# A change to a kernel

A Trainium2 kernel in raw Bass. Each change is traced through the code before it is run; then its result is given, and at the end why.

## The inputs

From the reference program:

~~~python
D_MODEL = 1024
BATCH = 1
SEQ = 512
DEPTH = 2
MEM_LEN = 256
N_MIXERS = 2
N_A = (DEPTH + N_MIXERS - 1) // N_MIXERS
N_B = DEPTH // N_MIXERS
ROPE_THETA = 10000.0
NORM_EPS = 1e-6
DA_HEADS = D_MODEL // 128
DA_QK_DIM = 64
DA_V_DIM = 2 * DA_QK_DIM
DA_Q_BLOCK = 128
DB_PAIRS = ((128, 1), (512, 4), (2048, 16))
DB_SLOTS = 8
DB_HEAD_DIM = 128
DB_Q_BLOCK = 64
XA_HEADS = 4
XA_HEAD_DIM = D_MODEL // XA_HEADS
D_FF = 4 * D_MODEL
kernel_name = 'hybrid_diff_dilated_encoder'
_drawn_inputs = setup_inputs
def setup_inputs(seed: int = 0) -> dict:
    key = jax.random.key(seed)
    ks = jax.random.split(key, 24)
    def gain(k, shape):
        return 1.0 + 0.05 * jax.random.normal(k, shape, jnp.float32)
    def weight(k, shape, fan_in):
        return jax.random.normal(k, shape, jnp.float32) * (fan_in ** -0.5)
    D = D_MODEL
    da_w = DA_HEADS * DA_V_DIM
    db_w = len(DB_PAIRS) * DB_SLOTS * DB_HEAD_DIM
    xa_w = XA_HEADS * XA_HEAD_DIM
    x = jax.random.normal(ks[0], (BATCH, SEQ, D), jnp.float32)
    mem = jax.random.normal(ks[1], (BATCH, MEM_LEN, D), jnp.float32)
    positions = (jnp.arange(SEQ, dtype=jnp.int32)[None, :]
                 + jax.random.randint(ks[2], (BATCH, 1), 0, 1024, dtype=jnp.int32))
    return {
        'x': x,
        'mem': mem,
        'positions': positions,
        'mix_pre_g': gain(ks[3], (DEPTH, D)),
        'mix_post_g': gain(ks[4], (DEPTH, D)),
        'da_w_qkv': weight(ks[5], (N_A, D, 3 * da_w), D),
        'da_lambda': 0.1 * jax.random.normal(ks[6], (N_A, 4, DA_QK_DIM), jnp.float32),
        'da_subln_g': gain(ks[7], (N_A, DA_V_DIM)),
        'da_w_o': weight(ks[8], (N_A, da_w, D), da_w),
        'db_w_qkv': weight(ks[9], (N_B, D, 3 * db_w), D),
        'db_w_o': weight(ks[10], (N_B, DB_SLOTS * DB_HEAD_DIM, D), DB_SLOTS * DB_HEAD_DIM),
        'xa_pre_g': gain(ks[11], (DEPTH, D)),
        'mem_g': gain(ks[12], (DEPTH, D)),
        'xa_wq': weight(ks[13], (DEPTH, D, xa_w), D),
        'xa_wkv': weight(ks[14], (DEPTH, D, 2 * xa_w), D),
        'xa_wo': weight(ks[15], (DEPTH, xa_w, D), xa_w),
        'xa_post_g': gain(ks[16], (DEPTH, D)),
        'ffn_pre_g': gain(ks[17], (DEPTH, D)),
        'w_up': weight(ks[18], (DEPTH, D, D_FF), D),
        'w_down': weight(ks[19], (DEPTH, D_FF, D), D_FF),
        'ffn_post_g': gain(ks[20], (DEPTH, D)),
    }
def setup_inputs(seed=0):
    import zlib
    import numpy as np
    out = dict(_drawn_inputs(seed))
    spreads = {}
    factors = {}
    for name, (base, spread) in spreads.items():
        noise = np.random.default_rng([zlib.crc32(name.encode()), seed]).standard_normal(out[name].shape)
        drawn = base * np.exp(spread * noise) if base else spread * noise
        out[name] = __import__('jax').numpy.asarray(drawn.astype(out[name].dtype))
    for name, factor in factors.items():
        out[name] = (out[name] * factor).astype(out[name].dtype)
    return out
~~~

## The kernel

This version passes the check below. Parts that the changes do not touch are left out, as marked.

~~~python
import math
from contextlib import ExitStack
import numpy as np
import concourse.bass as bass
from concourse import mybir
D = 1024
S = 512
MEM = 256
P = 128
KT = D // P
NB = 512
EPS = 1e-6
THETA = 10000.0
DA_HEADS, DA_DQ = 8, 64
LAMBDA_INIT = 0.8 - 0.6 * math.exp(-0.3 * 0)
GROUPS, DB_DH = 3, 128
HALF = 4
DIL = 4
RADIUS = 64
XA_HEADS, XA_DH = 4, 256
XB = XA_DH // P
FF = 4 * D
CHUNKS = FF // D
# ... lines 24 to 28 left out
    for at, dh in ((0, DA_DQ), (2, DB_DH)):
# ... lines 30 to 42 left out
def numbered(names, sizes):
    at, n = {}, 0
    for name, size in zip(names, sizes):
        at[name] = n
        n += size
    return at, n
UNITS, TOTAL_UNITS = numbered(
    ["qkv0", "o0", "kv0", "xq0", "xo0", "ff0", "qkv1a", "qkv1b", "o1", "kv1", "xq1", "xo1", "ff1"],
    [6, 2, 4, 2, 2, 4 * CHUNKS, 3 * GROUPS, 3 * GROUPS, 2, 4, 2, 2, 4 * CHUNKS])
SPLIT_NAMES = ["pre0", "o0", "mem0", "xpre0", "xo0", "fpre0", "ff0", "pre1", "o1", "mem1", "xpre1", "xo1",
               "fpre1", "ff1"]
SPLITS, _ = numbered(SPLIT_NAMES, [KT * CHUNKS if n.startswith("ff") else KT for n in SPLIT_NAMES])
STAGED_NAMES = [n for n in SPLIT_NAMES if n not in ("o0", "xo0", "o1", "xo1")]
STAGED, _ = numbered(STAGED_NAMES, [KT * CHUNKS if n.startswith("ff") else KT for n in STAGED_NAMES])
STAT_NAMES = ["pre0", "mem0", "mix0", "xpre0", "xa0", "fpre0", "ff0",
              "pre1", "mem1", "mix1", "xpre1", "xa1", "fpre1", "ff1"]
# ... lines 59 to 66 stand in the diff
    return before + (POOLED[name] - 1 if k is None else k)
def stat_bank(name):
    return 4 * (STAT_BEFORE[name] % 2) + 3
def banks_out(u, m, ii=0, nb=4):
    return ii * 4 + (4 * (u // 2) + (m + 1) * (4 // nb))
def residue(ap, r):
    return ap.rearrange("p (l r) -> p r l", r=DIL)[:, r]
def build(nc, x, mem, positions, gains, consts, lam, subln_g, da_w_qkv, da_w_o, db_w_qkv, db_w_o,
# ... lines 75 to 78 left out
    AX = mybir.AxisListType
    def tiles(w):
        return w.rearrange("(r a p) (n c) -> r n p a c", a=2, p=P, c=NB)
    with ExitStack() as ctx:
        def sb(name, shape, dt=f32, scope=ctx):
            return scope.enter_context(nc.sbuf_tensor(name, shape, dt))
        def sem(name):
            return ctx.enter_context(nc.semaphore(name))
        x_sb = sb("x_sb", [P, KT, S])
        y_sb = sb("y_sb", [P, KT, S])
        act_hi = sb("act_hi", [P, KT, S], f32r)
        act_lo = sb("act_lo", [P, KT, S], f32r)
# ... lines 91 to 93 left out
        cos_sb = sb("cos_sb", [P, 1, S])
        sin_sb = sb("sin_sb", [P, 1, S])
        posf = sb("posf", [P, S])
        mask = sb("mask", [P, DIL, S + 2 * P], bf16)
        stage = sb("stage", [P, 2, S])
        half = sb("half", [P, 2, S])
        rstd = sb("rstd", [P, S])
# ... lines 101 to 103 left out
        lam_w = sb("lam_w", [P, 8])
# ... lines 105 to 110 left out
        small = sb("small", [P, 2, 8])
# ... lines 112 to 129 left out
        with ExitStack() as scope:
            xq = sb("xq", [P, KT, S], scope=scope)
# ... lines 132 to 134 left out
            mem_hi = sb("mem_hi", [P, KT, MEM], f32r, scope=scope)
            mem_lo = sb("mem_lo", [P, KT, MEM], f32r, scope=scope)
# ... lines 137 to 140 left out
        ps = ctx.enter_context(nc.psum_tensor("ps", [P, 8, NB], f32))
# ... lines 142 to 146 left out
        bank_out = [sem("bank_out0"), sem("bank_out1")]
# ... lines 148 to 158 left out
        rope_done = sem("rope_done")
# ... lines 160 to 166 left out
        tables_scaled = sem("tables_scaled")
        x_loaded = [sem(f"x_loaded{j}") for j in range(KT // 2)]
# ... lines 169 to 208 left out
        att_d = Attention("diff", DA_HEADS, S // P)
        att_l = [Attention(f"dil{h}", HALF, S // P + 2, wide=True) for h in range(2)]
        att_x = [Attention(f"cross{i}", XA_HEADS, MEM // P, narrow=True) for i in range(2)]
# ... lines 212 to 216 left out
        def _(sp):
# ... lines 218 to 236 left out
            def after_attention(layer, att):
# ... lines 238 to 250 left out
                up, down = tiles(w_up[layer]), tiles(w_down[layer])
# ... lines 252 to 278 left out
        def _(pool):
# ... lines 280 to 320 left out
            for n in range(16):
                u = UNITS["qkv0"] + n // 4
                dst = (q0 if n < 8 else k0)[:, n % 8:n % 8 + 1, :]
# ... lines 324 to 359 left out
        def _(act):
            def heads_of(g, ii=0):
                act.wait_ge(raw_loaded[g % 4], ii * 32 + 16 * (g // 4 + 1))
                if g >= 2:
                    v, j = divmod(g - 2, 4)
                    if j < 3:
                        act.wait_ge(pair_used, ii * 6 + (3 * v + j + 1))
                    else:
                        act.wait_ge(bank_done, ii * 8 + 4 * (v + 1))
                nc.scalar.activation(w_hi[:, g % 2], raw[:, g % 4], ACT.Copy).then_inc(w_hi_ready, 1)
            def unit(u, bank=None, ii=0, nb=4, between=None):
                for m in range(4):
                    if m < 2:
                        heads_of(4 * u + 2 + m, ii)
                        if between:
                            between(m)
                for m in range(4):
                    if m % 2 == 0 and u + 1 < TOTAL_UNITS:
                        heads_of(4 * u + 4 + m // 2, ii)
                    if bank and m < nb:
                        bank(m)
                    if between and m % 2 == 1:
                        between(2 + m // 2)
            def copies(u, dst, nb=4, width=NB, scale=None, squares_at=None, between=None):
                def bank(m):
                    src = ps[:, 4 * (u % 2) + m, 0:width]
                    act.wait_ge(bank_done, 4 * u + (m + 1) * (4 // nb))
                    if squares_at is not None:
                        nc.scalar.activation(sq[:, squares_at + m, 0:width], src, ACT.Square).then_inc(sq_ready, 1)
                    nc.scalar.activation(dst(m), src, ACT.Copy, scale=scale(m) if scale else 1.0
                                         ).then_inc(bank_out[u % 2], 4 // nb)
                unit(u, bank, nb=nb, between=between)
            def root(name, width=S):
                n = STATS[name]
                act.wait_ge(stat_done, n + 1)
                nc.scalar.activation(rstd[:, 0:width], ps[:, stat_bank(name), 0:width], ACT.Ln,
                                     bias=eps[:, 0:1], scale=1.0 / D).then_inc(ln_done, 1)
                act.wait_ge(ln_done, n + 1)
                nc.scalar.activation(rstd[:, 0:width], rstd[:, 0:width], ACT.Exp,
                                     scale=-0.5).then_inc(rstd_ready, 1)
# ... lines 400 to 408 stand in the diff
            def post_norm(post):
                return lambda k: act.wait_ge(x_ready, KT * post + k + 1)
            def copy_columns(first_unit, n):
# ... lines 412 to 415 left out
            def sines(layer):
                act.wait_ge(angles, 2 * layer + 1)
                s = C_SIGN1 if layer else C_SIGN0
                nc.scalar.activation(sin_sb[:, 0, :], y_sb[:, 2, :], ACT.Sin, scale=cst[:, s:s + 1]).then_inc(tables, 1)
                act.wait_ge(angles, 2 * layer + 2)
                nc.scalar.activation(cos_sb[:, 0, :], y_sb[:, 3, :], ACT.Sin).then_inc(tables, 1)
                nc.scalar.preload_act_table_set("natural_log_exp_and_others")
            def attention(a, exp, *events):
                for t in range(a.n + max(e[0] for e in events) + 1):
                    if t < a.n:
                        act.wait_ge(a.taken, t + 1)
                        if t > a.lag:
                            act.wait_ge(a.turned, t - a.lag)
                        exp(a, t)
                    if a.lag <= t < a.n + a.lag:
                        n = t - a.lag
                        act.wait_ge(a.turned, n + 1)
                        if n >= 2:
                            act.wait_ge(a.weighed, n - 1)
                        nc.scalar.activation(a.p[:, n % 2, 0:a.blocks * P], a.turned_all(n),
                                             ACT.Copy).then_inc(a.pT, 1)
                    for after, event in events:
                        h, off = divmod(t - after, a.steps)
                        if off == 0 and 1 <= h <= a.heads:
                            event(a, h - 1)
# ... lines 441 to 456 stand in the diff
            def by_column(ap):
                return ap.rearrange("p (r l) -> p r l", r=DIL)
            def dilated_to_y(a, h):
# ... lines 460 to 466 left out
            def first_half_split(k):
                def event(a, h):
                    if h == 0:
                        act.wait_ge(att_l[0].o_out, k + 1)
                        nc.scalar.activation(act_hi[:, k, :], y_sb[:, k, :], ACT.Copy).then_inc(hi_ready, 1)
                return event
            def diff_out(a, h):
# ... lines 474 to 476 left out
                nc.scalar.activation(stage[:, h % 2, :], ps[:, 6 + h % 2, :], ACT.Square).then_inc(sub_sq, 1)
                nc.scalar.activation(y_sb[:, h, :], ps[:, 6 + h % 2, :], ACT.Copy).then_inc(a.o_out, 1)
            def diff_root(a, h):
# ... lines 480 to 482 left out
                nc.scalar.activation(half[:, h % 2, :], ps[:, 5, :], ACT.Ln, bias=eps[:, 0:1],
                                     scale=1.0 / P).then_inc(sub_ln, 1)
                act.wait_ge(sub_ln, h + 1)
                nc.scalar.activation(half[:, h % 2, :], half[:, h % 2, :], ACT.Exp,
                                     scale=-0.5).then_inc(sub_rstd, 1)
            def diff_head(a, h):
                act.wait_ge(sub_y, h + 1)
                nc.scalar.activation(act_hi[:, h, :], y_sb[:, h, :], ACT.Copy).then_inc(hi_ready, 1)
            def head_split(a, h):
                act.wait_ge(a.weighed, a.steps * (h + 1))
                for b in range(XB):
                    nc.scalar.activation(act_hi[:, XB * h + b, :], ps[:, 6 + b, :], ACT.Copy).then_inc(hi_ready, 1)
            nc.scalar.preload_act_table_set("natural_log_exp_and_others")
# ... lines 496 to 502 stand in the diff
                        sines(layer)
                    if j == 1 and layer == 0:
                        act.wait_ge(lam_sums, 2)
                        nc.scalar.activation(lam_w[:, 2:4], lam_w[:, 0:2], ACT.Exp).then_inc(lam_exp, 1)
# ... lines 507 to 513 left out
            for n in range(2):
                copies(u + 4 + n, lambda m, n=n: v0[:, m, n * NB:(n + 1) * NB],
                       scale=lambda m: rstd_cols[:, m:m + 1])
            attention(att_d, exp_diff, (2, diff_out), (5, diff_root), (7, diff_head))
            for layer in range(2):
                if layer == 1:
                    for h in range(2):
                        u = UNITS["qkv1a" if h == 0 else "qkv1b"]
                        unit(u, lambda m: root("pre1") if m == 0 and h == 0 else None,
                             between=tables_between(1) if h == 0 else None)
# ... lines 524 to 530 left out
                        for g in range(GROUPS):
                            copies(u + g, lambda m, g=g: v1[:, g, m, :],
                                   scale=lambda m, g=g: rstd_cols[:, m + (DIL if g else 0):][:, 0:1])
# ... lines 534 to 546 left out
                def mem_heads(j):
                    for k in (2 * j, 2 * j + 1):
                        staged_head(f"mem{layer}", k, mem_hi, MEM)
                copies(u, lambda m: y_sb[:, m, :], squares_at=0, between=mem_squares)
                copies(u + 1, lambda m: y_sb[:, 4 + m, :], squares_at=4, between=mem_heads)
                root(f"mix{layer}")
# ... lines 553 to 566 stand in the diff
                for n in range(2):
# ... lines 568 to 574 stand in the diff
                        n = 4 * up + m
                        act.wait_ge(bank_out[(u + up) % 2], banks_out(u + up, m, c * 2))
                        act.wait_ge(hi_ready, c * KT + (split + n - 1))
                        act.wait_ge(lo_ready, c * KT + (split + n - 1))
# ... lines 579 to 595 left out
                def y_squares(j):
                    for k in (2 * j, 2 * j + 1):
                        act.wait_ge(bank_out[(v + 2 + k // 4) % 2], banks_out(v + 2 + k // 4, k % 4))
                        nc.scalar.activation(sq[:, k, :], y_sb[:, k, :], ACT.Square).then_inc(sq_ready, 1)
                unit(v + 3, between=y_squares)
# ... lines 601 to 607 stand in the diff
            def step(ins):
                nonlocal steps
                steps += 1
                ins.then_inc(dve_step, 1)
                dve.wait_ge(dve_step, steps)
            def rests_of(g, ii=0):
                dve.wait_ge(w_hi_ready, ii * 8 + (g + 1))
                nc.vector.tensor_tensor(w_lo[:, g % 2], raw[:, g % 4], w_hi[:, g % 2].bitcast(f32),
                                        ALU.subtract).then_inc(w_lo_ready, 1)
            def unit(u, bank=None, ii=0, between=None, done=2, ahead=2):
                for j in range(2):
                    if 2 + j >= done:
                        rests_of(4 * u + 2 + j, ii)
                    if between:
                        between(j)
                for m in range(4):
                    if m % 2 == 0 and u + 1 < TOTAL_UNITS:
                        rests_of(4 * u + 4 + m // 2, ii)
                    if m == 3 and ahead == 3:
                        rests_of(4 * u + 6, ii)
                    if bank:
# ... lines 629 to 638 stand in the diff
                    if n0 + m >= 2:
                        dve.wait_ge(rope_done, ii * 8 + (n0 + m - 1))
                    for at in range(0, P, swap):
                        to = at ^ swap
                        last = nc.vector.tensor_tensor(half[to:to + swap, m % 2:m % 2 + 1, :],
                                                       src[at:at + swap], sin_sb[at:at + swap], ALU.mult)
                    last.then_inc(bank_out[u % 2], 1)
                unit(u, bank, ii, **kw)
            def rest(name, k, dst_lo, hi, source):
                dve.wait_ge(hi_ready, SPLITS[name] + k + 1)
# ... lines 649 to 654 left out
            def mem_tile(layer, i):
                name = f"mem{layer}"
                if i < KT:
                    stage_free(name, i)
                    nc.vector.scalar_tensor_tensor(stage[:, i % 2, 0:MEM], mem_sb[:, i, :], gcol(layer, "mem_g", i),
                                                   rstd[:, 0:MEM], ALU.mult, ALU.mult).then_inc(staged, 1)
# ... lines 661 to 690 stand in the diff
                step(nc.vector.tensor_scalar(angle, posf[:, :], cst[:, inv:inv + 1], None, ALU.mult))
                step(nc.vector.tensor_scalar(turns, angle, 1.0 / (2 * math.pi), None, ALU.mult))
                step(nc.vector.tensor_scalar(turns, turns, 12582912.0, None, ALU.add))
# ... lines 694 to 699 left out
                nc.vector.tensor_scalar(y_sb[:, 3, :], turns, -1.0, math.pi / 2, ALU.mult, ALU.add).then_inc(angles, 1)
            def attention(a, take, probs, *events):
                mids = 0
                def mid(ins):
                    nonlocal mids
                    mids += 1
                    ins.then_inc(a.mid, 1)
                    dve.wait_ge(a.mid, mids)
                for t in range(a.n + max([1] + [e[0] for e in events]) + 1):
                    if t < a.n:
                        dve.wait_ge(a.scores, t + 1)
                        take(a, t, mid)
                    if 1 <= t <= a.n:
                        probs(a, t - 1, mid)
                    for after, event in events:
# ... lines 715 to 737 stand in the diff
                e = a.e[:, t % (a.lag + 1), 0:a.blocks * P]
                nc.vector.tensor_scalar(e, e, small[:, t % 2, 6:7], None, ALU.mult).then_inc(a.probs, 1)
            def probs_diff(a, t, mid):
                s = small[:, t % 2]
# ... lines 742 to 754 stand in the diff
            for i in range(3, KT + 2):
                renew0(i)
            def angles_between(layer):
                def between(j):
                    if j != 0:
                        return
                    if layer == 0:
                        prepare()
                    reduced_angles(layer)
                return between
            def prepare():
# ... lines 766 to 772 left out
                for n in range(2):
                    nc.vector.tensor_reduce(lam_w[:, n:n + 1], lam_sb[:, 2 * n, :], AX.X, ALU.add).then_inc(lam_sums, 1)
                dve.wait_ge(constants, 4)
                step(nc.vector.tensor_reduce(phase4[:, :], ident[:, :].rearrange("p (a b) -> p b a", b=DIL), AX.X, ALU.add))
# ... lines 777 to 786 stand in the diff
            dve.wait_ge(lam_exp, 1)
            step(nc.vector.tensor_tensor(lam_w[:, 4:5], lam_w[:, 3:4], lam_w[:, 2:3], ALU.subtract))
            step(nc.vector.tensor_scalar(lam_w[:, 5:6], lam_w[:, 4:5], -LAMBDA_INIT, None, ALU.add))
            def diff_scale(h):
                dve.wait_ge(sub_rstd, h + 1)
                nc.vector.scalar_tensor_tensor(y_sb[:, h, :], y_sb[:, h, :], subg[:, 1:2], half[:, h % 2, :],
# ... lines 793 to 799 stand in the diff
                k = HALF + h
                rest("o1", k, by_token(act_lo[:, k, :]), by_token(act_hi[:, k, :]),
                     ps[:, 6 + h % 2, :].rearrange("p (r l) -> p r l", r=DIL))
# ... lines 803 to 807 left out
            for layer in range(2):
                if layer == 1:
                    for h in range(2):
                        u = UNITS["qkv1a" if h == 0 else "qkv1b"]
                        n0 = 16 + 8 * GROUPS * h
                        def rope(kind, g, ii, **kw):
# ... lines 814 to 820 stand in the diff
                            rope(1, bass.ds(g, 1), g)
                            rope(2, bass.ds(g + 1, 1), g)
                        rope(2 * GROUPS - 1, slice(GROUPS - 1, GROUPS), 0)
# ... lines 824 to 832 left out
                def mem_rests(j):
                    if j == 0:
                        dve.wait_ge(rstd_ready, STATS[f"mem{layer}"] + 1)
                        mem_tile(layer, 0)
                    for i in (2 * j + 1, 2 * j + 2):
                        mem_tile(layer, i)
                unit(u)
# ... lines 840 to 866 stand in the diff
                        n = 4 * up + m
                        dve.wait_ge(bank_done, c * 16 + (4 * (u + up) + m + 1))
                        dve.wait_ge(staged, c * KT + (first + n - 1))
                        nc.vector.scalar_tensor_tensor(half[:, n % 2, :], ps[:, 4 * ((u + up) % 2) + m, :], 0.0,
                                                       rstd[:, :], ALU.max, ALU.mult
                                                       ).then_inc(bank_out[(u + up) % 2], 1)
# ... lines 873 to 875 left out
                def square_rest(n, c):
                    dve.wait_ge(hi_ready, c * KT + (split + n + 1))
                    nc.vector.tensor_tensor(ff_lo[:, n, :], stage[:, n % 2, :], ff_hi[:, n, :].bitcast(f32),
                                            ALU.subtract).then_inc(lo_ready, 1)
                def share_of(down, c):
                    v = u + 2 + down
                    def bank(m):
                        tile = y_sb[:, 4 * down + m, :]
                        dve.wait_ge(bank_done, c * 16 + (4 * v + m + 1))
                        dve.wait_ge(bank_out[v % 2], banks_out(v - 2, m, c * 2))
                        nc.vector.tensor_tensor(tile, ps[:, 4 * (v % 2) + m, :], tile,
                                                ALU.add).then_inc(bank_out[v % 2], 1)
                    return bank
                def first_bank(m):
                    if m == 0:
                        dve.wait_ge(rstd_ready, STATS[f"fpre{layer}"] + 1)
# ... lines 892 to 901 left out
                unit(u + 4 * c + 1, relus_of(1, c))
                square_rest(KT - 1, c)
                unit(u + 4 * c + 2, share_of(0, c))
# ... lines 905 to 911 stand in the diff
            def unit(u, hi, lo, split, ii=0, split_ii=0, tokens=None, nb=4, width=NB, last_bank=None, before=None):
                s = 4 * (u % 2)
                if u >= 2:
                    pe.wait_ge(bank_out[u % 2], ii * 4 + 4 * (u // 2))
                for j in range(4):
                    if j == 3 and before:
                        before()
                    pe.wait_ge(w_lo_ready, ii * 8 + (4 * u + j + 1))
                    for a in range(2):
                        k = 2 * j + a
                        pe.wait_ge(lo_ready, split_ii * KT + (split + k + 1))
                        for m in range(nb):
                            if last_bank and k == 0 and m == 3:
                                last_bank()
                            wh, wl = w_hi[:, j % 2, a], w_lo[:, j % 2, a]
                            if tokens is None:
                                c = slice(m * P, (m + 1) * P)
                                passes = ((wl[:, c], hi[:, k]), (wh[:, c], lo[:, k]), (wh[:, c], hi[:, k]))
                            else:
                                th, tl = tokens(hi[:, k], m), tokens(lo[:, k], m)
                                passes = ((tl, wh), (th, wl), (th, wh))
                            for n, (left, right) in enumerate(passes):
                                last = nc.tensor.matmul(ps[:, s + m, 0:width], left, right,
                                                        start=(k == 0 and n == 0), stop=(k == KT - 1 and n == 2))
                            if k == KT - 1:
                                last.then_inc(bank_done, 4 // nb)
                    if j < 3:
                        last.then_inc(pair_used, 1)
            def natural(ap, m):
                return ap[:, m * P:(m + 1) * P]
            def statistic(name, part=None, squares=sq):
                v, width = STAT_BEFORE[name], squares.shape[-1]
                bank = ps[:, stat_bank(name), 0:width]
                if part != 1:
                    if v >= 2:
                        pe.wait_ge(bank_out[v % 2], 4 * (v // 2))
                    pe.wait_ge(sq_summed, summed(name))
                    last = nc.tensor.matmul(bank, ones[:, :], squares[:, 0, :], start=True, stop=(part is None))
                if part == 1:
                    for k in range(4, KT):
                        pe.wait_ge(sq_ready, KT * STATS[name] + k + 1)
                        last = nc.tensor.matmul(bank, ones[:, :], squares[:, k, :], start=False, stop=(k == KT - 1))
                if part != 0:
                    last.then_inc(stat_done, 1)
            def sums_read(name):
                return lambda: pe.wait_ge(ln_done, STATS[name] + 1)
# ... lines 958 to 966 left out
            def attention(a, scores, scores_read, per_step, weigh, o_free, head_stat=None):
                for t in range(a.n + a.lag + 3):
                    if t < a.n:
                        if t >= a.depth:
                            pe.wait_ge(scores_read, per_step * (t - a.depth + 1))
                        scores(t // a.steps, t % a.steps, t).then_inc(a.scores, 1)
                    if a.lag <= t < a.n + a.lag:
                        n = t - a.lag
                        pe.wait_ge(a.probs, n + 1)
                        copied = n if a.single else n - 1
                        if copied > 0:
                            pe.wait_ge(a.pT, copied)
                        for b in range(a.blocks):
                            last = nc.tensor.transpose(a.turn_banks(n, b),
                                                       a.e[:, n % (a.lag + 1), b * P:(b + 1) * P], ident[:, :])
                        last.then_inc(a.turned, 1)
                    if a.lag < t <= a.n + a.lag:
                        n = t - a.lag - 1
                        pe.wait_ge(a.pT, n + 1)
                        if n % a.steps == 0:
                            o_free(n // a.steps)
                        weigh(n // a.steps, n % a.steps, n).then_inc(a.weighed, 1)
                    h, off = divmod(t - 4, a.steps)
                    if head_stat and off == 0 and 1 <= h <= a.heads:
                        head_stat(h - 1)
# ... lines 992 to 995 left out
                return o_free
            def p_of(a, n, b):
                return a.p[:, n % 2, b * P:(b + 1) * P]
# ... lines 999 to 1006 stand in the diff
                unit(u + 4 + n, act_hi, act_lo, SPLITS["pre0"], tokens=natural, last_bank=read if n == 0 else None)
            pe.wait_ge(rope_done, 16)
            for n in range(2):
                pe.wait_ge(bank_out[(u + 4 + n) % 2], banks_out(u + 4 + n, 3))
# ... lines 1011 to 1027 left out
            attention(att_d, scores_diff, att_d.exps, 2, weigh_diff, o_read(att_d), head_stat)
            pe.wait_ge(att_d.o_out, DA_HEADS)
            for layer in range(2):
                if layer == 1:
# ... lines 1032 to 1039 stand in the diff
                        unit(u + 2 * GROUPS - 1, act_hi, act_lo, split)
                        read = columns(u + 2 * GROUPS, 2) if h == 0 else None
                        for g in range(GROUPS):
                            unit(u + 2 * GROUPS + g, act_hi, act_lo, split, tokens=natural if g == 0 else residue,
                                 last_bank=read if g == 0 else None)
                        pe.wait_ge(rope_done, 16 + 8 * GROUPS * (h + 1))
                        for g in range(GROUPS):
                            v = u + 2 * GROUPS + g
                            pe.wait_ge(bank_out[v % 2], banks_out(v, 3))
# ... lines 1049 to 1066 left out
                        else:
                            def o_split(head):
                                if head >= 2:
                                    pe.wait_ge(lo_ready, SPLITS["o1"] + HALF + head - 1)
                            attention(att_l[h], scores_dilated, att_l[h].taken, 1, weigh_dilated, o_split)
                o = UNITS[f"o{layer}"]
                split = SPLITS[f"o{layer}"]
# ... lines 1074 to 1077 left out
                statistic(f"mix{layer}", 1)
                u = UNITS[f"kv{layer}"]
                split = SPLITS[f"mem{layer}"]
# ... lines 1081 to 1091 stand in the diff
                def scores_cross(h, s, t):
                    v, m = divmod(XB * h + XB - 1, 4)
                    pe.wait_ge(bank_out[(u + v) % 2], banks_out(u + v, m))
# ... lines 1095 to 1105 left out
                def split_read(h):
                    if h >= 1:
                        pe.wait_ge(lo_ready, SPLITS[f"xo{layer}"] + XB * h)
# ... lines 1109 to 1111 left out
                unit(u, act_hi, act_lo, SPLITS[f"xo{layer}"])
                unit(u + 1, act_hi, act_lo, SPLITS[f"xo{layer}"], before=lambda: statistic(f"xa{layer}", 0))
                statistic(f"xa{layer}", 1)
# ... lines 1115 to 1121 stand in the diff
                    unit(u + 3, *down, c * 2, split_ii=c)
                    unit(u + 4, *up, c * 2)
                c = CHUNKS - 1
# ... lines 1125 to 1158 left out
~~~

## The check

Each version is built for the chip and then run in the instruction-level simulator with its race detector on. The run must end, and the outputs must be finite and agree with the reference within bounds. A version can fail by a data race, a semaphore race, a deadlock, NaN or inf, wrong values, a read of memory that it has not written, or a refusal by the build. The simulator fills memory that was never written with NaN and refuses most reads of bytes that still belong to an earlier tile.

## Change 1, to the kernel above

~~~diff
--- before.py
+++ after.py
@@ -59,8 +59,10 @@
 STATS, _ = numbered(STAT_NAMES, [1] * len(STAT_NAMES))
 STAT_BEFORE = {"pre0": UNITS["qkv0"] + 1, "ff0": UNITS["qkv1a"], "pre1": UNITS["qkv1a"] + 1, "ff1": TOTAL_UNITS}
 for _l in "01":
-    STAT_BEFORE.update({"mem" + _l: UNITS["o" + _l] + 1, "mix" + _l: UNITS["kv" + _l], "xpre" + _l: UNITS["xq" + _l],
+    STAT_BEFORE.update({"mem" + _l: UNITS["o" + _l] + 1, "mix" + _l: UNITS["kv" + _l], "xpre" + _l: UNITS["xq" + _l] + 1,
                         "xa" + _l: UNITS["ff" + _l], "fpre" + _l: UNITS["ff" + _l] + 1})
+PLAN = [(0, None), (1, None), (2, None), (None, 0), (3, None), (None, 1), (4, None), (None, 2), (5, None),
+        (None, 3), (6, None), (None, 4), (7, None), (None, 5), (None, 6), (None, 7), (None, 8)]
 POOLED = {n: 4 if n[:2] in ("mi", "xa", "ff") else KT for n in STAT_NAMES}
 def summed(name, k=None):
     before = sum(POOLED[n] - 1 for n in STAT_NAMES[:STATS[name]])
@@ -400,9 +402,8 @@
             def staged_head(name, k, dst, width=S):
                 act.wait_ge(staged, STAGED[name] + k + 1)
                 nc.scalar.activation(dst[:, k, :], stage[:, k % 2, 0:width], ACT.Copy).then_inc(hi_ready, 1)
-            def renew(name, i, x_new, slack=1):
-                if slack <= i < KT + slack:
-                    k = i - slack
+            def renew(name, k, x_new):
+                if k is not None and 0 <= k < KT:
                     x_new(k)
                     nc.scalar.activation(sq[:, k, :], x_sb[:, k, :], ACT.Square).then_inc(sq_ready, 1)
                     staged_head(name, k, act_hi)
@@ -441,16 +442,16 @@
             def exp_diff(a, t):
                 for c in range(2):
                     nc.scalar.activation(a.e[:, t % (a.lag + 1), c * S:(c + 1) * S], ps[:, a.score_bank(t) + c, :], ACT.Exp,
-                                         bias=small[:, t % 2, 2 + c:3 + c], scale=DA_DQ ** -0.5,
+                                         bias=small[:, t % 2, 2 + c:3 + c],
                                          accum_out=small[:, t % 2, 4 + c:5 + c]).then_inc(a.exps, 1)
             def exp_cross(a, t):
                 nc.scalar.activation(a.e[:, t % (a.lag + 1), 0:MEM], ps[:, a.score_bank(t), 0:MEM], ACT.Exp,
-                                     bias=small[:, t % 2, 2:3], scale=XA_DH ** -0.5,
+                                     bias=small[:, t % 2, 2:3],
                                      accum_out=small[:, t % 2, 4:5]).then_inc(a.exps, 1)
             def exp_dilated(a, t):
                 w = a.blocks * P
                 nc.scalar.activation(a.e[:, t % 3, 0:w], a.e[:, t % 3, 0:w], ACT.Exp,
-                                     bias=small[:, t % 2, 2:3],
+                                     bias=small[:, t % 2, 2:3], scale=-1.0,
                                      accum_out=small[:, t % 2, 4:5]).then_inc(a.exps, 1)
             def by_token(ap):
                 return ap.rearrange("p (l r) -> p r l", r=DIL)
@@ -496,7 +497,7 @@
             heads_of(0)
             heads_of(1)
             for i in range(KT + 2):
-                renew("pre0", i, lambda k: act.wait_ge(x_loaded[k // 2], 16))
+                renew("pre0", i - 1, lambda k: act.wait_ge(x_loaded[k // 2], 16))
             def tables_between(layer):
                 def between(j):
                     if j == 1:
@@ -553,14 +554,13 @@
                 u = UNITS[f"kv{layer}"]
                 for n in range(4):
                     def between(j, n=n):
-                        renew(f"xpre{layer}", 4 * n + j, post_norm(3 * layer), 2)
+                        renew(f"xpre{layer}", PLAN[4 * n + j][1], post_norm(3 * layer))
                     if n < 2:
                         copies(u + n, lambda m, n=n: xv[:, m, n * NB:(n + 1) * NB], nb=2, between=between)
                     else:
                         copies(u + n, lambda m, n=n: xk[:, 4 * (n - 2) + m, :], width=MEM, between=between)
                 u = UNITS[f"xq{layer}"]
-                root(f"xpre{layer}")
-                unit(u)
+                unit(u, lambda m: root(f"xpre{layer}") if m == 0 else None)
                 unit(u + 1)
                 attention(att_x[layer], exp_cross, (3, head_split))
                 u = UNITS[f"xo{layer}"]
@@ -568,7 +568,7 @@
                     copies(u + n, lambda m, n=n: y_sb[:, 4 * n + m, :], squares_at=4 * n)
                 root(f"xa{layer}")
                 for i in range(KT + 2):
-                    renew(f"fpre{layer}", i, post_norm(3 * layer + 1))
+                    renew(f"fpre{layer}", i - 1, post_norm(3 * layer + 1))
                 u, first, split = UNITS[f"ff{layer}"], STAGED[f"ff{layer}"], SPLITS[f"ff{layer}"]
                 def squares_of(up, c):
                     def bank(m):
@@ -601,7 +601,7 @@
                 root(f"ff{layer}")
                 if layer == 0:
                     for i in range(KT + 2):
-                        renew("pre1", i, post_norm(2))
+                        renew("pre1", i - 1, post_norm(2))
         @block.vector
         def _(dve):
             steps = 0
@@ -629,10 +629,10 @@
                         bank(m)
                     if between and m % 2 == 1:
                         between(2 + m // 2)
-            def rope_banks(u, dst, n0, swap, ii=0, layer=None, **kw):
+            def rope_banks(u, dst, n0, swap, ii=0, scaling=None, **kw):
                 def bank(m):
-                    if layer is not None and m == 0:
-                        scale_tables(layer)
+                    if m == 0 and scaling:
+                        scaling()
                     src = ps[:, 4 * (u % 2) + m:4 * (u % 2) + m + 1, :]
                     dve.wait_ge(bank_done, ii * 8 + (4 * u + m + 1))
                     nc.vector.tensor_tensor(dst(m), src, cos_sb[:, :, :], ALU.mult)
@@ -661,30 +661,42 @@
                 if i >= 1:
                     dve.wait_ge(staged, STAGED[name] + i)
                     rest(name, i - 1, mem_lo[:, i - 1, :], mem_hi[:, i - 1, :], stage[:, (i - 1) % 2, 0:MEM])
-            def renew(name, layer, gains_name, i, x_new, post_norm=None, slack=1):
-                if i < KT and post_norm:
+            def renew(name, layer, gains_name, i, s, x_new, post_norm=None):
+                if i is not None and i < KT and post_norm:
                     g_layer, g_name = post_norm
                     nc.vector.scalar_tensor_tensor(y_sb[:, i, :], y_sb[:, i, :], gcol(g_layer, g_name, i),
                                                    rstd[:, :], ALU.mult, ALU.mult).then_inc(y_scaled, 1)
-                if name and slack <= i < KT + slack:
-                    k = i - slack
+                if name and s is not None and 0 <= s < KT:
+                    k = s
                     x_new(k)
                     stage_free(name, k)
                     nc.vector.tensor_scalar(stage[:, k % 2, :], x_sb[:, k, :], gcol(layer, gains_name, k), None,
                                             ALU.mult).then_inc(staged, 1)
-                if name and slack < i <= KT + slack:
-                    k = i - slack - 1
+                if name and s is not None and s >= 1:
+                    k = s - 1
                     dve.wait_ge(staged, STAGED[name] + k + 1)
                     rest(name, k, act_lo[:, k, :], act_hi[:, k, :], stage[:, k % 2, :])
             def x_added(post):
                 return lambda k: dve.wait_ge(x_ready, KT * post + k + 1)
-            def scale_tables(layer):
+            scalings = 0
+            def scale_tables(layer, factor):
+                nonlocal scalings
                 dve.wait_ge(rstd_ready, STATS[f"pre{layer}"] + 1)
                 dve.wait_ge(tables, 2 * layer + 2)
                 for table in (cos_sb, sin_sb):
-                    nc.vector.tensor_tensor(table[:, 0, :], table[:, 0, :], rstd[:, :],
+                    nc.vector.scalar_tensor_tensor(table[:, 0, :], table[:, 0, :], factor, rstd[:, :],
+                                                   ALU.mult, ALU.mult).then_inc(tables_scaled, 1)
+                scalings += 2
+                dve.wait_ge(tables_scaled, scalings)
+            def unscale_tables(factor):
+                nonlocal scalings
+                last_query = UNITS["qkv0"] + 1
+                dve.wait_ge(bank_out[last_query % 2], banks_out(last_query, 3))
+                for table in (cos_sb, sin_sb):
+                    nc.vector.tensor_scalar(table[:, 0, :], table[:, 0, :], factor, None,
                                             ALU.mult).then_inc(tables_scaled, 1)
-                dve.wait_ge(tables_scaled, 2 * layer + 2)
+                scalings += 2
+                dve.wait_ge(tables_scaled, scalings)
             def reduced_angles(layer):
                 inv = C_INV1 if layer else C_INV0
                 angle, turns, r = y_sb[:, 0, :], y_sb[:, 1, :], y_sb[:, 2, :]
@@ -715,23 +727,20 @@
                         h, off = divmod(t - after, a.steps)
                         if off == 0 and 1 <= h <= a.heads:
                             event(h - 1)
-            def take_max(width, count, scale):
+            def take_max(width, count):
                 def take(a, t, mid):
                     b = a.score_bank(t)
-                    mid(nc.vector.tensor_reduce(small[:, t % 2, 0:count], ps[:, b:b + count, 0:width], AX.X, ALU.max))
-                    nc.vector.tensor_scalar(small[:, t % 2, 2:2 + count], small[:, t % 2, 0:count], -scale, None,
-                                            ALU.mult).then_inc(a.taken, 1)
+                    nc.vector.tensor_reduce(small[:, t % 2, 2:2 + count], ps[:, b:b + count, 0:width], AX.X, ALU.max,
+                                            negate=True).then_inc(a.taken, 1)
                 return take
             def take_masked(a, t, mid):
                 if t >= 3:
                     dve.wait_ge(a.turned, t - 2)
                 w, b = a.blocks * P, a.score_bank(t)
-                mid(nc.vector.tensor_tensor_reduce(
+                nc.vector.tensor_tensor_reduce(
                     out=a.e[:, t % 3, 0:w], in0=ps[:, b:b + 2, :].rearrange("p b c -> p (b c)")[:, 0:w],
-                    in1=mask[:, t % DIL, :], scale=DB_DH ** -0.5, scalar=-3.0e38, op0=ALU.add, op1=ALU.max,
-                    accum_out=small[:, t % 2, 0:1]))
-                nc.vector.tensor_scalar(small[:, t % 2, 2:3], small[:, t % 2, 0:1], -1.0, None,
-                                        ALU.mult).then_inc(a.taken, 1)
+                    in1=mask[:, t % DIL, :], scale=-DB_DH ** -0.5, scalar=3.0e38, op0=ALU.add, op1=ALU.min,
+                    accum_out=small[:, t % 2, 2:3]).then_inc(a.taken, 1)
             def probs_plain(a, t, mid):
                 dve.wait_ge(a.exps, t + 1)
                 mid(nc.vector.reciprocal(small[:, t % 2, 6:7], small[:, t % 2, 4:5]))
@@ -742,13 +751,12 @@
                 e = a.e[:, t % 3]
                 dve.wait_ge(a.exps, 2 * t + 2)
                 mid(nc.vector.reciprocal(s[:, 6:8], s[:, 4:6]))
-                mid(nc.vector.tensor_scalar(s[:, 7:8], s[:, 7:8], lam_w[:, 5:6], None, ALU.mult))
-                mid(nc.vector.tensor_scalar(e[:, S:2 * S], e[:, S:2 * S], s[:, 7:8], None, ALU.mult))
+                mid(nc.vector.tensor_scalar(e[:, S:2 * S], e[:, S:2 * S], s[:, 7:8], lam_w[:, 5:6], ALU.mult, ALU.mult))
                 nc.vector.scalar_tensor_tensor(e[:, 0:S], e[:, 0:S], s[:, 6:7], e[:, S:2 * S], ALU.mult,
                                                ALU.add).then_inc(a.probs, 1)
             dve.wait_ge(gain_loaded, 16)
             rests_of(0)
-            renew0 = lambda i: renew("pre0", 0, "mix_pre_g", i, lambda k: dve.wait_ge(x_loaded[k // 2], 16))
+            renew0 = lambda i: renew("pre0", 0, "mix_pre_g", i, i - 1, lambda k: dve.wait_ge(x_loaded[k // 2], 16))
             for i in range(3):
                 renew0(i)
             rests_of(1)
@@ -777,10 +785,11 @@
                 nc.vector.tensor_scalar(phase4[:, :], phase4[:, :], -MASKED, MASKED, ALU.mult,
                                         ALU.add).then_inc(phase_ready, 1)
             u = UNITS["qkv0"]
+            scalings_at = {0: lambda: scale_tables(0, DA_DQ ** -0.5), 2: lambda: unscale_tables(DA_DQ ** 0.5)}
             for n in range(4):
                 dst = q0 if n < 2 else k0
                 rope_banks(u + n, lambda m, dst=dst, n=n: dst[:, 4 * (n % 2) + m:4 * (n % 2) + m + 1, :],
-                           4 * n, DA_DQ // 2, layer=0 if n == 0 else None, done=3 if n else 2, ahead=3,
+                           4 * n, DA_DQ // 2, scaling=scalings_at.get(n), done=3 if n else 2, ahead=3,
                            between=angles_between(0) if n == 0 else None)
             unit(u + 4, done=3)
             unit(u + 5)
@@ -793,7 +802,7 @@
                                                ALU.mult, ALU.mult).then_inc(sub_y, 1)
             def diff_rest(h):
                 rest("o0", h, act_lo[:, h, :], act_hi[:, h, :], y_sb[:, h, :])
-            attention(att_d, take_max(S, 2, DA_DQ ** -0.5), probs_diff, (6, diff_scale), (8, diff_rest))
+            attention(att_d, take_max(S, 2), probs_diff, (6, diff_scale), (8, diff_rest))
             def by_token(ap):
                 return ap.rearrange("p (l r) -> p r l", r=DIL)
             def dilated_rest(h):
@@ -814,7 +823,7 @@
                             rope_banks(u + kind, lambda m: (k1 if kind % 2 else q1)[:, g, m, :],
                                        n0 + 4 * kind, DB_DH // 2, ii, **kw)
                         if h == 0:
-                            rope(0, slice(0, 1), 0, layer=1, between=angles_between(1))
+                            rope(0, slice(0, 1), 0, scaling=lambda: scale_tables(1, 1.0), between=angles_between(1))
                         else:
                             rope(0, slice(0, 1), 0)
                         with dve.Fori(0, GROUPS - 1) as g:
@@ -840,27 +849,30 @@
                 unit(u + 1, between=mem_rests)
                 u = UNITS[f"kv{layer}"]
                 dve.wait_ge(rstd_ready, STATS[f"mix{layer}"] + 1)
+                def planned(at):
+                    renew(f"xpre{layer}", layer, "xa_pre_g", *PLAN[at], x_added(3 * layer), (layer, "mix_post_g"))
                 for n in range(4):
-                    unit(u + n, between=lambda j, n=n: renew(
-                        f"xpre{layer}", layer, "xa_pre_g", 4 * n + j, x_added(3 * layer), (layer, "mix_post_g"), 2))
+                    unit(u + n, between=lambda j, n=n: planned(4 * n + j))
+                planned(16)
                 u = UNITS[f"xq{layer}"]
                 for n in range(2):
                     def queries(m, n=n):
                         if n == 0 and m == 0:
                             dve.wait_ge(rstd_ready, STATS[f"xpre{layer}"] + 1)
                         dve.wait_ge(bank_done, 4 * (u + n) + m + 1)
-                        nc.vector.tensor_tensor(xq[:, 4 * n + m, :], ps[:, 4 * ((u + n) % 2) + m, :], rstd[:, :],
-                                                ALU.mult).then_inc(bank_out[(u + n) % 2], 1)
+                        nc.vector.scalar_tensor_tensor(xq[:, 4 * n + m, :], ps[:, 4 * ((u + n) % 2) + m, :],
+                                                       XA_DH ** -0.5, rstd[:, :], ALU.mult, ALU.mult
+                                                       ).then_inc(bank_out[(u + n) % 2], 1)
                     unit(u + n, queries)
                 def head_rests(h):
                     for k in range(XB * h, XB * (h + 1)):
                         rest(f"xo{layer}", k, act_lo[:, k, :], act_hi[:, k, :], ps[:, 6 + k % XB, :])
-                attention(att_x[layer], take_max(MEM, 1, XA_DH ** -0.5), probs_plain, (3, head_rests))
+                attention(att_x[layer], take_max(MEM, 1), probs_plain, (3, head_rests))
                 for n in range(2):
                     unit(UNITS[f"xo{layer}"] + n)
                 dve.wait_ge(rstd_ready, STATS[f"xa{layer}"] + 1)
                 for i in range(KT + 2):
-                    renew(f"fpre{layer}", layer, "ffn_pre_g", i, x_added(3 * layer + 1), (layer, "xa_post_g"))
+                    renew(f"fpre{layer}", layer, "ffn_pre_g", i, i - 1, x_added(3 * layer + 1), (layer, "xa_post_g"))
                 u, first, split = UNITS[f"ff{layer}"], STAGED[f"ff{layer}"], SPLITS[f"ff{layer}"]
                 def relus_of(up, c, index=0):
                     def bank(m):
@@ -905,7 +917,7 @@
                 unit(u + 4 * c + 3, share_of(1, c))
                 dve.wait_ge(rstd_ready, STATS[f"ff{layer}"] + 1)
                 for i in range(KT + 2):
-                    renew("pre1" if layer == 0 else None, 1, "mix_pre_g", i, x_added(3 * layer + 2),
+                    renew("pre1" if layer == 0 else None, 1, "mix_pre_g", i, i - 1, x_added(3 * layer + 2),
                           (layer, "ffn_post_g"))
         @block.tensor
         def _(pe):
@@ -999,8 +1011,9 @@
             pe.wait_ge(constants, 4)
             u = UNITS["qkv0"]
             for n in range(4):
-                unit(u + n, act_hi, act_lo, SPLITS["pre0"], before=(lambda: statistic("pre0")) if n == 0 else None,
-                     last_bank=sums_read("pre0") if n == 1 else None)
+                if n == 1:
+                    statistic("pre0")
+                unit(u + n, act_hi, act_lo, SPLITS["pre0"], last_bank=sums_read("pre0") if n == 1 else None)
             pe.wait_ge(rstd_ready, STATS["pre0"] + 1)
             read = columns(u + 4, 1)
             for n in range(2):
@@ -1032,8 +1045,9 @@
                     split = SPLITS["pre1"]
                     for h in range(2):
                         u = UNITS["qkv1a" if h == 0 else "qkv1b"]
-                        unit(u, act_hi, act_lo, split, last_bank=sums_read("ff0") if h == 0 else None,
-                             before=(lambda: statistic("pre1")) if h == 0 else None)
+                        unit(u, act_hi, act_lo, split, last_bank=sums_read("ff0") if h == 0 else None)
+                        if h == 0:
+                            statistic("pre1")
                         with pe.Fori(0, GROUPS - 1) as g:
                             unit(u + 1, act_hi, act_lo, split, g, last_bank=sums_read("pre1"))
                             unit(u + 2, act_hi, act_lo, split, g)
@@ -1081,11 +1095,10 @@
                 for n in range(2):
                     unit(u + n, mem_hi, mem_lo, split, tokens=natural, nb=2)
                 for n in range(2, 4):
-                    unit(u + n, mem_hi, mem_lo, split, width=MEM, last_bank=sums_read(f"mix{layer}"),
-                         before=(lambda: statistic(f"xpre{layer}")) if n == 3 else None)
+                    unit(u + n, mem_hi, mem_lo, split, width=MEM, last_bank=sums_read(f"mix{layer}"))
                 u = UNITS[f"xq{layer}"]
-                unit(u, act_hi, act_lo, SPLITS[f"xpre{layer}"], last_bank=sums_read(f"xpre{layer}"))
-                unit(u + 1, act_hi, act_lo, SPLITS[f"xpre{layer}"])
+                unit(u, act_hi, act_lo, SPLITS[f"xpre{layer}"], before=lambda: statistic(f"xpre{layer}"))
+                unit(u + 1, act_hi, act_lo, SPLITS[f"xpre{layer}"], last_bank=sums_read(f"xpre{layer}"))
                 for n in range(4):
                     v = UNITS[f"kv{layer}"] + n
                     pe.wait_ge(bank_out[v % 2], banks_out(v, 3))
@@ -1115,7 +1128,8 @@
                 u = UNITS[f"ff{layer}"]
                 up = (act_hi, act_lo, SPLITS[f"fpre{layer}"])
                 down = (ff_hi, ff_lo, SPLITS[f"ff{layer}"])
-                unit(u, *up, last_bank=sums_read(f"xa{layer}"), before=lambda: statistic(f"fpre{layer}"))
+                unit(u, *up, last_bank=sums_read(f"xa{layer}"))
+                statistic(f"fpre{layer}")
                 with pe.Fori(0, CHUNKS - 1) as c:
                     unit(u + 1, *up, c * 2, last_bank=sums_read(f"fpre{layer}"))
                     unit(u + 2, *down, c * 2, split_ii=c)
~~~

### Trace

1. Hunks in order.
- `STAT_BEFORE["xpre"]` becomes xq+1, so `stat_bank` changes. New `PLAN` has 17 pairs.
- ACT `renew` takes k directly.
- `exp_diff` and `exp_cross` lose `scale`; `exp_dilated` gains `scale=-1.0`.
- ACT renews pass i-1; xpre follows `PLAN`; `root(xpre)` moves into unit xq, bank 0.
- DVE `rope_banks` takes `scaling`; `renew` takes i and s separately.
- `scale_tables` gains a factor; new `unscale_tables`; `tables_scaled` is counted by `scalings`.
- `take_max` and `take_masked` write `small[:, t%2, 2:]` in one instruction; their `mid` goes.
- `probs_diff` fuses two multiplies.
- DVE kv units run `planned`; `xq` is scaled by XA_DH**-0.5.
- PE: statistics pre0, pre1 and fpre move after their unit; xpre moves to j=3 of xq; `sums_read(xpre)` moves to xq+1.

2. Units: qkv0 0, o0 6, kv0 8, xq0 12, xo0 14, ff0 16, qkv1a 32, qkv1b 41, o1 50, kv1 52, xq1 56. xpre0 has v=13 and bank 4*1+3=7 (xpre1: 57, bank 7). Is bank 7 free at j=3 of unit 12? `statistic` waits `bank_out[1] >= 4*(13//2)=24`, which is units 1 to 11. Unit 11's four `copies` read banks 4 to 7 and raise it to 24. Unit 12 writes banks 0 to 3. Unit 13 writes bank 7 only after `last_bank` waits `ln_done`. Both sides are guarded.

3. Does PE's new position close a cycle? Before j=3 of unit 12 it needs `sq_summed`, from ACT squares k=0..7, issued during kv units (`PLAN` indices 3,5,7,9,11,13,14,15 give 0..7). Index 16 gives 8 and is never reached on ACT. ACT in unit 12 issues heads 50, 51, then 52 (needs `pair_used` for j=2 of unit 12), then `root` waits `stat_done`. Head 51 precedes `root`, so PE's j=3 has its weights. Head 53 needs `bank_done >= 52`, which needs DVE rest 51, issued before `queries(0)`. Ln precedes head 53 and waits on nothing of unit 13, so unit 13's wait for `ln_done` is met. No cycle forms here.

4. `PLAN` run on DVE: index 0,1,2 scale y0,y1,y2; 3 stages 0; 4 scales y3; 5 stages 1 and rests 0; 12 scales y7; 13 stages 5, rests 4; 14 stages 6; 15 stages 7, rests 6; `planned(16)` has s=8, skips staging, rests 7. Every stage k follows scale k (stage 4 at 11, scale 4 at 6). Totals are 8 `y_scaled`, 8 `staged`, 8 rests, as before. DVE at index 4n+j rests k=s-1, whose head ACT issued at an earlier index; ACT at the same index waits for DVE's stage. DVE `between(j)` j<2 follows rest 4u+2+j and ACT issues both heads similarly; index 13 (j=1): DVE needs head 47, ACT issues it at m=1 before `between(1)`. Index 14: DVE needs head 48 and hi 5, both before ACT's `between(2)`; ACT first copies banks 0,1 of unit 11, which need rest 47, already done. The pool lines are left out. The order holds.

5. Is `rstd` overwritten under the mix scaling? `root(xpre)` follows `stat_done`, which follows all squares, each after `x_ready`, which counts 8 tiles after `y_scaled`. The last read (index 12) is therefore complete. For i-1 callers, s=-1 does nothing, s=0..7 stage, s=1..8 rest k=0..7; i=9 gives s=8. Same work as the old slack 1.

6. pre0 after unit 0: v=1, bank 7, `stat_done` follows `sq_summed`; PE order puts it before unit 1, whose bank 7 waits `ln_done`. ACT's unit 0 code with `root("pre0")` is left out. By the layer-1 form, `root` sits at m=0 after heads 34*4-type index 4u+4 and before 4u+5. PE finishes unit u with head 4u+3 and rest 4u+3. On DVE, rest 4u+3 is at j=1, before `scaling()` at m=0 waits `rstd_ready`. `between(0)` (angles) precedes rest 4u+3 but waits on nothing from the statistic. ACT `sines` at j==1 precedes `root`. The chain completes; pre1 (v=33) waits `bank_out[1] >= 64` and `sums_read("ff0")` concerns bank 3. fpre (v=17): rest 67 precedes `first_bank`; xa's part 0 used bank 3. No bank is shared with a live group.

7. Table scaling. Unit 0 multiplies by 1/8·rstd; q units 0,1 use it; unit 2, m=0 multiplies by 8, exact. The write must follow reads of unit 1: `banks_out(1, 3)` = 0+4 = 4 on `bank_out[1]`, reached by the last sin multiply of bank 3. Waits on `tables_scaled` are 2, 4, then 6 for layer 1; `rope(0, ...)` is outside `Fori`, so the Python counter is right. Does another engine wait on `tables_scaled` with old counts? ACT `sines` shows none; pool lines are left out. Layer 1 uses 1.0, and `take_masked` keeps its scale.

8. Arithmetic. Diff and cross: scores arrive scaled, bias is -max, Exp scale default; correct. Dilated: e = -(s+mask)·c, accumulator min = -max; Exp(-e + min) = exp(z - max). Initial 3e38 suits min. `probs_diff` has two fp32 pointer scalars, the same dtype as the Trainium skill page "DVE: scalar operands, raw-bit mode, write accounting and state across instructions" requires. The `xq` op has one PSUM input. The Trainium skill does not say whether `negate=True` or `accum_out` with min builds.

9. Slot `small[:, t%2, 2:4]`: written by take(t), read by ACT exp(t-2). What orders exp(t-2) before take(t)? In DVE's loop, iteration t-1 runs probs(t-2), which waits `a.exps >= t-1` (diff `2t-2`), before iteration t. That is a semaphore on the exp itself. Write-after-write against take(t-2): `taken` was waited on by ACT, whose `exps` DVE waited on. Closed.

10. Removed `mid` waits. Old take had a self-wait that also ordered earlier DVE work. `probs` writes `small[..6:8]` at t, and probs(t-2) read it as a scalar in its final unwaited instruction; probs(t-1)'s `mid` waits on a later DVE instruction, and the queue is strict FIFO per the Trainium skill page "PSUM — Partial Sum Buffer". In `probs_diff` the reciprocal has `mid`, the fused multiply has `mid`, so both read-after-writes are guarded. `take_masked` writes `e[t%3]` after `turned >= t-2`, which follows `probs(t-3)`. Across attentions, take(0) writes columns 2:4, last read by exps that DVE waited on. `mids` still counts traced calls.

11. `planned(16)` rest 7 waits `staged` then `hi_ready` at split+8, raised by ACT index 15, which needs only stage 7. PE needs lo 7 at j=3, a=1. `act_hi` overwrite happens later than before for k=0 (index 3 versus 2), so no reader of o-unit data is newly exposed.

12. Weighing. No certain fault was found. Remaining risks: builder refusal of `negate=True` or the min accumulation, an unseen wait on `tables_scaled`, and unseen pool timing. The riskiest new access is the xpre statistic into bank 7, closed by `pe.wait_ge(bank_out[v % 2], 4 * (v // 2))` and `last_bank=sums_read(f"xpre{layer}")` on unit xq+1. The version is expected to pass.

Verdict before the run: it passes the check (chance of passing: 66 in 100).

### Result

The version passed the check.

## Why change 1 passed

A near version failed with a data race:

~~~text
RaceCondition: Single-core race (core 0)
WRITE(sin_sb) without proper synchronization with prior op READ(sin_sb) which is DVE instruction #85, but this WRITE is only synchronized with DVE instructions through #83.
Prior Instruction I-4150 : DVE TensorTensor wait:S[rope_done]>=6 out=[dt.float32@half_set+33280:[[1024, 32], [1, 512]]] in=[dt.float32@ps_set+3584:[[4096, 32], [1, 512]], dt.float32@sin_sb_set:[[512, 32], [1, 512]]] op=AluOpType.mult 
[cut]
~~~

From that version to this one:

~~~diff
--- before.py
+++ after.py
@@ -691,4 +691,6 @@
             def unscale_tables(factor):
                 nonlocal scalings
+                last_query = UNITS["qkv0"] + 1
+                dve.wait_ge(bank_out[last_query % 2], banks_out(last_query, 3))
                 for table in (cos_sb, sin_sb):
                     nc.vector.tensor_scalar(table[:, 0, :], table[:, 0, :], factor, None,
~~~

The most fragile place is the new `unscale_tables`. It rewrites `cos_sb` and `sin_sb` in place at m=0 of unit 2 of qkv0, while the rope multiplies of unit 1, the last query unit, read those tables on the same engine.

The prior read in the message is found by its wait, `dve.wait_ge(rope_done, ii * 8 + (n0 + m - 1))`. With n0=4 and m=3 that is 6, matching `wait:S[rope_done]>=6` on I-4150, so the prior read is the first sin multiply of unit 1, bank 3. Its operands agree: 32 partitions (swap 32), PSUM offset 3584 = 7×512, `half` offset 33280 = 32×1024+512.

The message shows the rule at work: on VectorE a write needs a wait or an explicit drain covering an earlier read, even on one engine, and the near version's write was covered only through #83 while the read was #85.

The added `dve.wait_ge(bank_out[last_query % 2], banks_out(last_query, 3))` waits for `bank_out[1]` to reach 4. Unit 1's four banks raise it, and the fourth increment sits on the last sin multiply of bank 3. The Trainium skill page "VectorE: DVE Perf Modes" documents stale same-engine reads after a write; harm from this write-after-read on a chip is not run.

The trace in hindsight. Step 7 decided it: `banks_out(1, 3)` = 4 on `bank_out[1]` is the wait the near version lacked. Step 12 ranked the bank 7 statistic riskiest instead.

Step 11 holds in "k=0 (index 3 versus 2), so no reader... newly exposed": k=5,6,7 now stage at 13,14,15 against the old 7,8,9, all later. The one false figure is the "34*4" of step 6: `root("pre1")` sits in unit 32, so head 4u+4 is 132 = 33×4; the order argued there is unaffected.

Steps 4, 5, 6 and 7 rested on left-out pool or ACT lines. Step 10 used queue order only behind the `mid` wait on a later DVE instruction, which fits the message's count of synchronization "through" an instruction.

The pass settles that `negate=True` and the min accumulation build, and that no unseen `tables_scaled` wait breaks.

To carry over. When a change adds an in-place rewrite of a table that earlier instructions on the same engine read, check that a semaphore wait counts up to the last of those reads or that an explicit drain stands behind them; the race detector does not accept program order in their place.
